# A change to a kernel

A Trainium2 kernel in raw Bass. Each change is traced through the code before it is run; then its result is given, and at the end why.

## The inputs

From the reference program:

~~~python
D_MODEL = 1024
BATCH = 1
SEQ = 1024
DEPTH = 1
CHUNK = 64
D_MIX = D_MODEL
D_A = D_MIX // 2
H_A = 4
C_A = D_A // H_A
MIX_BLOCK = 128
D_B = D_MIX - D_A
HEAD_DIM = 64
H_B = D_B // HEAD_DIM
KV_B = 2
GQA = H_B // KV_B
WINDOW = 128
WIN_CHUNKS = WINDOW // CHUNK
N_BUCKETS = 32
MAX_DISTANCE = 128
IN_WIDTH = 2 * D_A + D_B + 2 * KV_B * HEAD_DIM
D_FF = -(-8 * D_MODEL // (3 * 256)) * 256
EPS = 1e-6
NEG = -1e30
kernel_name = "hybrid_sgu_swa_sink_t5_trunk"
_drawn_inputs = setup_inputs
def setup_inputs(seed: int = 0) -> dict:
    key = jax.random.key(seed)
    ks = jax.random.split(key, 18)
    f32 = jnp.float32
    nrm = lambda k, shape, s: jax.random.normal(k, shape, f32) * s
    return {
        "x": nrm(ks[0], (BATCH, SEQ, D_MODEL), 1.0),
        "mix_norm_g": 1.0 + nrm(ks[1], (DEPTH, D_MODEL), 0.05),
        "w_in": nrm(ks[2], (DEPTH, D_MODEL, IN_WIDTH), D_MODEL ** -0.5),
        "sgu_ln_g": 1.0 + nrm(ks[3], (DEPTH, D_A), 0.05),
        "sgu_ln_b": nrm(ks[4], (DEPTH, D_A), 0.02),
        "sgu_w": nrm(ks[5], (DEPTH, H_A, MIX_BLOCK, MIX_BLOCK), MIX_BLOCK ** -0.5),
        "sgu_b": 1.0 + nrm(ks[6], (DEPTH, H_A, MIX_BLOCK), 0.1),
        "sinks": nrm(ks[7], (DEPTH, H_B), 0.5),
        "rel_bias": nrm(ks[8], (N_BUCKETS, H_B), 0.5),
        "group_norm_g": 1.0 + nrm(ks[9], (DEPTH, D_MIX), 0.05),
        "w_out": nrm(ks[10], (DEPTH, D_MIX, D_MODEL), D_MIX ** -0.5),
        "ffn_norm_g": 1.0 + nrm(ks[11], (DEPTH, D_MODEL), 0.05),
        "w_gate": nrm(ks[12], (DEPTH, D_MODEL, D_FF), D_MODEL ** -0.5),
        "w_up": nrm(ks[13], (DEPTH, D_MODEL, D_FF), D_MODEL ** -0.5),
        "w_down": nrm(ks[14], (DEPTH, D_FF, D_MODEL), D_FF ** -0.5),
        "final_norm_g": 1.0 + nrm(ks[15], (D_MODEL,), 0.05),
    }
def setup_inputs(seed=0):
    import zlib
    import numpy as np
    out = dict(_drawn_inputs(seed))
    spreads = {}
    factors = {'sgu_ln_g': 11.454, 'sgu_ln_b': 27.865, 'sinks': 46.696, 'sgu_b': 3.105}
    for name, (base, spread) in spreads.items():
        noise = np.random.default_rng([zlib.crc32(name.encode()), seed]).standard_normal(out[name].shape)
        drawn = base * np.exp(spread * noise) if base else spread * noise
        out[name] = __import__('jax').numpy.asarray(drawn.astype(out[name].dtype))
    for name, factor in factors.items():
        out[name] = (out[name] * factor).astype(out[name].dtype)
    return out
~~~

## The kernel

This version passes the check below. Parts that the changes do not touch are left out, as marked.

~~~python
import concourse.bass as bass
from concourse import mybir
from contextlib import ExitStack
def bucket_runs(chunk, window, n_buckets, max_distance):
    nb = n_buckets // 2
    exact = nb // 2
    assert max_distance == exact * 2 ** ((nb - exact) // 2)
    def bucket(rel):
        n = abs(rel)
        far = n if n < exact else min(exact + (n * n // (exact * exact)).bit_length() - 1, nb - 1)
        return (nb if rel > 0 else 0) + far
    runs = []
    for at, rel in enumerate(range(1 - window, chunk)):
# ... lines 14 to 18 left out
def hybrid_trunk_layer(nc, x, mix_norm_g, w_in, sgu_ln_g, sgu_ln_b, sgu_w, sgu_b, sinks, rel_bias,
# ... lines 20 to 22 left out
    P = 128
# ... lines 24 to 36 left out
    FT = w_gate.shape[1] // P
    IT = FT // 2
# ... lines 39 to 45 left out
    def at(name, kb, shape, dtype=F32):
        n = 4
        for s in shape[1:]:
            n *= s
        offset = BASE + int(kb * 1024)
        assert offset + n <= nc.sbuf_usable_end, name
        return nc.alloc_sbuf_tensor_at(name, shape, dtype, offset=offset)
# ... lines 53 to 63 left out
    raw = [at(f"raw{s}", 160 + 4 * s, [P, D]) for s in range(2)]
    vn = at("vn", 168, [P, T, DA])
    mix_gB = at("mix_gB", 184, [P, D])
    bsB = at("bsB", 188, [P, HA, P])
    sgu_raw = at("sgu_raw", 190, [P, HA, P])
    u_sb = at("u_sb", 184, [P, C])
    ya_raw = [at(f"ya_raw{s}", 186 + 2 * s, [P, C]) for s in range(2)]
    ya_sq = at("ya_sq", 190, [P, HT, P])
    kT, vT = at("kT", 192, [P, CH + ROWS]), at("vT", 196.25, [P, CH + ROWS])
    ident = at("ident", 200.5, [P, P])
    small = at("small", 201, [P, 256])
    sgu_wT, Bc = at("sgu_wT", 202, [P, HA, P]), at("Bc", 204, [P, HA, P])
    NV = K + 2 * HA
    vecs, ones = at("vecs", 206, [NV, P]), at("ones", 206.5, [P, P])
    qT = [at("qT0", 168, [P, NCH // 2, G, CH]), at("qT1", 0, [P, NCH // 2, G, CH])]
    Vz = at("Vz", 176, [P, NCH, 3, DH])
    bias = at("bias", 188, [P, KV, 2, WIN])
    S = at("S", 8, [P, KV, 2, 2, WIN])
    pT = at("pT", 12, [P, 2, C])
    yb = [at(f"yb{s}", 16 + 4 * s, [P, 2, G, P], F32R) for s in range(2)]
    yb_raw = at("yb_raw", 24, [P, G, P])
    ya = at("ya", 96, [P, T, 2, HA, P], F32R)
    woA_hi, woA_lo = at("woA_hi", 64, [P, HA, D], F32R), at("woA_lo", 80, [P, HA, D], F32R)
    woB_hi, woB_lo = at("woB_hi", 32, [P, G, D], F32R), at("woB_lo", 48, [P, G, D], F32R)
    woB_raw = [at(f"woB_raw{j}", 144 + 4 * j, [P, D]) for j in range(4)]
    xr = [at(f"xr{s}", a, [P, D]) for s, a in enumerate((160, 164, 26))]
    x2n = at("x2n", 196.25, [P, D])
    ffn_gB = at("ffn_gB", 202, [P, D])
    x2_sq_last = at("x2_sq_last", 16, [P, D])
    QT = HT
    B11 = at("B11", 128, [P, QT, 2, 4, P], F32R)
    B21 = at("B21", 144, [P, QT, 2, 4, P], F32R)
    T14_raw, T14_lo = at("T14_raw", 96, [P, QT, 2, 4, P]), at("T14_lo", 96, [P, QT, 2, 4, P], F32R)
    T23_raw, T23_lo = at("T23_raw", 112, [P, QT, 2, 4, P]), at("T23_lo", 112, [P, QT, 2, 4, P], F32R)
    B22_raw, B22_lo = at("B22_raw", 0, [P, QT, 4, P]), at("B22_lo", 0, [P, QT, 4, P], F32R)
    COMBO_RAW = {"T1": T14_raw[:, :, 0], "T4": T14_raw[:, :, 1], "T2": T23_raw[:, :, 0], "T3": T23_raw[:, :, 1], "B22": B22_raw[:]}
    COMBO_LO = {"T1": T14_lo[:, :, 0], "T4": T14_lo[:, :, 1], "T2": T23_lo[:, :, 0], "T3": T23_lo[:, :, 1], "B22": B22_lo[:]}
    COMBO_HI = {n: at(n + "_hi", a, [P, QT, 4, P], F32R)[:] for n, a in (("T2", 8), ("T1", 16), ("T3", 32), ("T4", 40), ("B22", 48))}
    COMBO_HI.update(B11=B11[:, :, 0], B21=B21[:, :, 0])
    COMBO_LO.update(B11=B11[:, :, 1], B21=B21[:, :, 1])
    LO_AT = {"P1": (168, 172), "P2": (176, 180), "P3": (184, 186), "P4": (88, 92), "P5": (72, 76), "P6": (64, 68), "P7": (80, 84)}
    HI_AT = {"P1": (170, 174), "P2": (178, 182), "P3": (202, 204), "P4": (90, 94), "P5": (74, 78), "P6": (66, 70), "P7": (82, 86)}
    w_r = {(p, m): at(f"{p}_raw{m}", LO_AT[p][m], [P, 4, P]) for p in LO_AT for m in range(2)}
    w_l = {(p, m): at(f"{p}_lo{m}", LO_AT[p][m], [P, 4, P], F32R) for p in LO_AT for m in range(2)}
# ... lines 108 to 114 stand in the diff
    Q1, Q2, Q4 = at("Q1", 196.25, [P, C]), at("Q2", 198.25, [P, C]), at("Q4", 160, [P, C])
    WQ = C // 2
    wd = at("wd", 162, [P, 4, WQ])
    SLOTS_AT = (128, 136, 144, 152, 64, 72, 80, 112, 120, 88, 96, 104)
    NSLOT = len(SLOTS_AT)
    ra = [at(f"ra{n}", a, [P, C]) for n, a in enumerate(SLOTS_AT)]
    ra_lo = [at(f"ra_lo{n}", a, [P, C], F32R) for n, a in enumerate(SLOTS_AT)]
    ra_hi = [at(f"ra_hi{n}", a + 2, [P, C], F32R) for n, a in enumerate(SLOTS_AT)]
    rb = [at(f"rb{n}", a + 4, [P, C]) for n, a in enumerate(SLOTS_AT)]
    rb_lo = [at(f"rb_lo{n}", a + 4, [P, C], F32R) for n, a in enumerate(SLOTS_AT)]
    rb_hi = [at(f"rb_hi{n}", a + 6, [P, C], F32R) for n, a in enumerate(SLOTS_AT)]
    Y = at("Y", 32, [P, T, D])
    fin_g = at("fin_g", 168, [P, D])
    junk = at("junk", 172, [P, D])
    c0 = [0]
    def cols(n):
        c0[0] += n
        assert c0[0] <= 256
        return small[:, c0[0] - n:c0[0]]
    gains = cols(NV)
    grp_g, ln_g, ln_b = gains[:, 0:K], gains[:, K:K + HA], gains[:, K + HA:NV]
    ssq_x, ms_x, rstd_x = cols(T), cols(T), cols(T)
    st_v, mv_v, ms_v, rstd_v = cols(6), cols(2 * T), cols(T), cols(T)
    ssq_ya, ssqA, msA, rA = cols(HA * T), cols(T), cols(T), cols(T)
    ssqB, msB, rB = cols(T), cols(T), cols(T)
    sinks_rep, neg_sink = cols(HB), cols(HB)
    smax, neg_m, sink_d, den, sink_e, den_all, rden = (cols(HB) for _ in range(7))
    minus_half = cols(T)
    late = at("late", 207, [P, 64])
    ssq2, ms2, rstd2 = late[:, 0:T], late[:, T:2 * T], late[:, 2 * T:3 * T]
    ssq_f, ms_f, rstd_f = late[:, 3 * T:4 * T], late[:, 4 * T:5 * T], late[:, 5 * T:6 * T]
    ssq_h, ms_h = late[:, 6 * T:6 * T + HT], late[:, 6 * T + HT:7 * T]
    bias_dram = nc.dram_tensor("bias_by_offset", [CH, HB, KW], F32, kind="Internal")
    x2_dram = nc.dram_tensor("x2_rows", [T, P, D], F32, kind="Internal")
    a_dram = {n: nc.dram_tensor(f"act_{n}", [IT, P, C], F32, kind="Internal") for n in ("A11", "A12", "A22", "S1", "S2", "S3", "S4")}
    wT_dram = nc.dram_tensor("w_down_T", [IT, 4, P, C], F32, kind="Internal")
    xt = x.rearrange("(t p) d -> t p d", p=P)
    ot = out.rearrange("(t p) d -> t p d", p=P)
    w_in_k = w_in.rearrange("(k p) n -> p k n", p=P)
    w_gate_k = w_gate.rearrange("(k p) n -> p k n", p=P)
    w_up_k = w_up.rearrange("(k p) n -> p k n", p=P)
    w_gu = (w_gate_k, w_up_k)
    w_down_f = w_down.rearrange("(f p) n -> f p n", p=P)
    COL = {"k": 2 * DA + HB * DH, "v": 2 * DA + HB * DH + KV * DH}
    ITEMS = ["k", "v", "u0", "u1", "u2", "u3", "A0", "A1", "A2", "q0", "A3", "q1", "q2", "q3"]
    SLOT = {"k": 0, "v": 1, "u0": 2, "u1": 3, "u2": 0, "u3": 1, "q0": 2, "q1": 3, "q2": 0, "q3": 1}
    UNITS = [(c, h) for c in ("k", "v", "u0", "u1", "u2", "u3") for h in range(2)]
    UNITS += [(f"q{t}", h) for h in range(2) for t in range(G)]
    FREE = {"u2": 2, "u3": 4, "q0": 6, "q1": 8, "q2": 10, "q3": 12}
    NI, NU0, NQ0, NQ1 = len(ITEMS), 4, 12, 16
    NU = len(UNITS)
    PR = ("P1", "P2", "P6", "P5", "P7", "P3", "P4")
    OPENS = ("P1", "P2", "P5")
    ROWS_OF = {"P1": "B11", "P2": "B21", "P3": "B22", "P4": "T4", "P5": "T1", "P6": "T2", "P7": "T3"}
# ... lines 169 to 175 stand in the diff
        return OUT.index((r, n)) + 1
    H2_BANK = {(r, kh): 2 if r >= T - 2 and kh else 7 for r in range(T) for kh in range(2)}
    COMBOS = ("T1", "T3", "B22", "T4")
    BANK_A = ((3, 4), (2, 7))
    BANK_B, BANK_C = (5, 6), (0, 1)
    DOWN_BANK = {"P1": (2, 7, 5, 6), "P2": (3, 4, 0, 1)}
    DOWN_BANK.update(P6=DOWN_BANK["P1"], P7=DOWN_BANK["P1"], P4=DOWN_BANK["P1"], P5=DOWN_BANK["P2"], P3=DOWN_BANK["P2"])
    DOWN_A = {"P1": "A11", "P2": "A12", "P3": "S4", "P4": "A22", "P5": "S1", "P6": "S2", "P7": "S3"}
    DOWN_T = {"P5": 1, "P6": 3, "P7": 0, "P4": 2}
    DOWN_W = {"P1": (0, 0), "P2": (1, 0), "P3": (1, 1)}
    DOWN_Y = {"P1": (0, 0), "P2": (0, 0), "P6": (0, 1), "P5": (HT, 1), "P7": (HT, 1), "P3": (0, 1), "P4": (HT, 0)}
    STEPS = [(p, j) for p in PR for j in range(IT)]
    NSTEP = len(STEPS)
    AHEAD = 5
# ... lines 190 to 196 stand in the diff
        return NP * i + IDX[p, m] + 1
    WARM = 30
    STORES = [[slice(0, D)]] * (T - 1) + [[slice(0, C), slice(C, D)]]
    with ExitStack() as ctx:
        ps = ctx.enter_context(nc.psum_tensor("ps", [P, 8, C], F32))
        def sem(name):
            return ctx.enter_context(nc.semaphore(name))
        ident_set, ident_ready, consts_ready, zero_ready = (sem(n) for n in ("ident_set", "ident_ready", "consts_ready", "zero_ready"))
        mixg_in, rel_in, setup_in, ffng_in, fin_in = (
            sem(n) for n in ("mixg_in", "rel_in", "setup_in", "ffng_in", "fin_in"))
        bias_out, bias_in, rel_built = sem("bias_out"), sem("bias_in"), sem("rel_built")
        setup_T, gains_ready, wT_copied, wT_ready, rowsum_done, Bc_ready, sinks_ready = (
            sem(n) for n in ("setup_T", "gains_ready", "wT_copied", "wT_ready", "rowsum_done", "Bc_ready", "sinks_ready"))
        x_in = [sem(f"x_in{s}") for s in range(3)]
        x_sq, x_mse, x_rstd, xn_ready, hT_T, hT_hi_ready, hT_ready = (
            sem(n) for n in ("x_sq", "x_mse", "x_rstd", "xn_ready", "hT_T", "hT_hi_ready", "hT_ready"))
        wv_in = [sem(f"wv_in{j}") for j in range(4)]
        wv_hi_ready, wv_split = sem("wv_hi_ready"), sem("wv_split")
        va_done, v_ready, v_bn, v_stats, v_mse, v_rstd, vn_ready = (
            sem(n) for n in ("va_done", "v_ready", "v_bn", "v_stats", "v_mse", "v_rstd", "vn_ready"))
        raw_in = [sem(f"raw_in{s}") for s in range(2)]
        item_hi, item_split, unit_done, unit_out = (sem(n) for n in ("item_hi", "item_split", "unit_done", "unit_out"))
        mix_done, ya_mixed, ya_mul, ya_hi_ready, ya_ready, ya_T, ya_squared, ya_summed, ssqA_ready, msA_ready, rA_ready = (
            sem(n) for n in ("mix_done", "ya_mixed", "ya_mul", "ya_hi_ready", "ya_ready", "ya_T", "ya_squared", "ya_summed",
                             "ssqA_ready", "msA_ready", "rA_ready"))
        Vz_zero, vwin_T, vwin_ready = sem("Vz_zero"), sem("vwin_T"), sem("vwin_ready")
        logits_done, s_added, s_max, negm_ready, sinkd_ready, p_ready, sinke_ready, den_ready, rden_ready, pn_ready = (
            sem(n) for n in ("logits_done", "s_added", "s_max", "negm_ready", "sinkd_ready", "p_ready", "sinke_ready",
                             "den_ready", "rden_ready", "pn_ready"))
        p_T, pT_ready, pv_done, ybraw_ready, yb_hi_ready, yb_ready, yb_T, yb_squared, msB_ready, rB_ready = (
            sem(n) for n in ("p_T", "pT_ready", "pv_done", "ybraw_ready", "yb_hi_ready", "yb_ready", "yb_T", "yb_squared",
                             "msB_ready", "rB_ready"))
        woB_in = [sem(f"woB_in{j}") for j in range(4)]
        woB_hi_ready, woB_split = sem("woB_hi_ready"), sem("woB_split")
        xr_in = [sem(f"xr_in{s}") for s in range(3)]
        x2_stored = [sem(f"x2_stored{s}") for s in range(3)]
        out_done, out_added, x2_sq, ms2_ready, rstd2_ready, x2n_ready, h2_T, h2_hi_ready, h2_ready = (
            sem(n) for n in ("out_done", "out_added", "x2_sq", "ms2_ready", "rstd2_ready", "x2n_ready", "h2_T",
                             "h2_hi_ready", "h2_ready"))
        A11_in, A12_in, A2_in = ([sem(f"{n}_in{m}") for m in range(2)] for n in ("A11", "A12", "A2"))
        w_hi_ready, w_split, w_summed = sem("w_hi_ready"), sem("w_split"), sem("w_summed")
        T2_raw, T4_raw, combo_raw, combo_hi, combo_ready = (sem(n) for n in ("T2_raw", "T4_raw", "combo_raw", "combo_hi", "combo_ready"))
        prod_done, copied, c_summed, silu_done, a_ready, a_summed = (
            sem(n) for n in ("prod_done", "copied", "c_summed", "silu_done", "a_ready", "a_summed"))
# ... lines 241 to 250 left out
        def _(sp):
# ... lines 252 to 307 left out
            for i in range(2):
                sp.dma_start(xr[i][:], xt[i]).then_inc(xr_in[i], 16)
            sp.wait_ge(unit_done, NQ1)
            sp.dma_start(xr[2][:], xt[2]).then_inc(xr_in[2], 16)
            sp.wait_ge(unit_done, NQ1 + 2)
            for t in range(G):
                for g in range(KV):
                    row = DA + (g * G + t) * DH
                    sp.dma_start(woB_raw[t][g * DH:(g + 1) * DH, :], w_out[row:row + DH, :]).then_inc(woB_in[t], 16)
            def weights(i, block, m, extra=False):
                kh, f = {"A11": (0, 0), "A12": (1, 0), "A21": (0, 1), "A22": (1, 1)}[block]
                src = w_gu[m][:, 4 * kh:4 * kh + 4, (2 * i + f) * P:(2 * i + f + 1) * P]
                if extra:
                    sp.dma_start(A11x[m][:], src).then_inc(A12_in[m], 16)
                elif block == "A11":
                    if i:
                        sp.wait_ge(prod_done, done_at(i - 1, "P1", m))
                    sp.dma_start(w_r["P1", m][:], src).then_inc(A11_in[m], 16)
                elif block == "A12":
                    if i:
                        sp.wait_ge(prod_done, done_at(i - 1, "P2", m))
                    sp.dma_start(w_r["P2", m][:], src).then_inc(A12_in[m], 16)
                elif block == "A21":
                    if i:
                        sp.wait_ge(w_summed, summed_at(i - 1, "S3", m))
                    sp.dma_start(A21s[m][:], src).then_inc(A2_in[m], 16)
                else:
                    if i:
                        sp.wait_ge(w_split, split_at(i - 1, "P4", m))
                    sp.dma_start(A22s[m][:], src).then_inc(A2_in[m], 16)
            for r in range(T):
                sp.wait_ge(out_added, out_at(r, 3))
                sp.dma_start(x2_dram.ap()[r], xr[r % 3][:]).then_inc(x2_stored[r % 3], 16)
                if r + 3 < T:
                    sp.wait_ge(x2_stored[r % 3], 16 * (r // 3 + 1))
                    sp.wait_ge(x2n_ready, r + 1)
                    sp.dma_start(xr[r % 3][:], xt[r + 3]).then_inc(xr_in[r % 3], 16)
                if r == 3:
                    sp.wait_ge(logits_done, HT)
                    for m in range(2):
                        weights(0, "A11", m)
                if r == 5:
                    sp.wait_ge(logits_done, T)
                    sp.wait_ge(s_added, 2 * T + 1)
                    for m in range(2):
# ... lines 353 to 358 stand in the diff
            def a_store(i, n):
                if n == "A11":
                    sp.wait_ge(a_ready, 4 * i + 1)
                    sp.dma_start(a_dram[n].ap()[i], U1[i % 2][:]).then_inc(A11_out[i % 2], 16)
                elif n == "A22":
                    sp.wait_ge(a_ready, 4 * i + 2)
                    sp.dma_start(a_dram[n].ap()[i], U5[:]).then_inc(A22_out, 16)
                elif n == "A12":
                    sp.wait_ge(a_ready, 4 * i + 4)
                    sp.dma_start(a_dram[n].ap()[i], U4[:]).then_inc(A12_S_out, 16)
                elif n == "S1":
                    sp.wait_ge(a_summed, 4 * i + 1)
                    sp.dma_start(a_dram[n].ap()[i], Q1[:]).then_inc(A12_S_out, 16)
                elif n == "S2":
                    sp.wait_ge(a_summed, 4 * i + 2)
                    sp.dma_start(a_dram[n].ap()[i], Q2[:]).then_inc(A12_S_out, 16)
                elif n == "S3":
                    sp.wait_ge(a_summed, 4 * i + 3)
                    sp.dma_start(a_dram[n].ap()[i], U2[:]).then_inc(A12_S_out, 16)
                else:
                    sp.wait_ge(a_summed, 4 * i + 4)
                    sp.dma_start(a_dram[n].ap()[i], Q4[:]).then_inc(A12_S_out, 16)
            def wd_load(n):
                i, q = n // 2, n % 2
                if n:
                    sp.wait_ge(wd_out, 16 * n)
                for f in range(2):
                    src = w_down_f[2 * i + f].rearrange("p (h n) -> p h n", h=2)[:, :, q * WQ:(q + 1) * WQ]
                    sp.dma_start(wd[:, 2 * f:2 * f + 2, :], src).then_inc(wd_in, 16)
            def wd_store(n):
                i, q = n // 2, n % 2
                sp.wait_ge(wd_summed, 4 * n + 4)
                dst = wT_dram.ap()[i].rearrange("t p n -> p t n")[:, :, q * WQ:(q + 1) * WQ]
                sp.dma_start(dst, wd[:]).then_inc(wd_out, 16)
            def step_load(s):
                p, j = STEPS[s]
                n = s % NSLOT
                if s >= NSLOT:
                    sp.wait_ge(step_done, s - NSLOT + 1)
                sp.dma_start(ra[n][:], a_dram[DOWN_A[p]].ap()[j]).then_inc(step_in[n], 16)
                if p in DOWN_W:
                    f, h = DOWN_W[p]
                    src = w_down_f[2 * j + f][:, h * C:(h + 1) * C]
                else:
                    src = wT_dram.ap()[j, DOWN_T[p]]
                sp.dma_start(rb[n][:], src).then_inc(step_in[n], 16)
            sp.wait_ge(x2_stored[0], 48)
            sp.wait_ge(x2_stored[1], 48)
            sp.wait_ge(x2n_ready, T)
            for i in range(IT):
                last = i == IT - 1
# ... lines 410 to 417 left out
                if i:
                    for n in ("A12", "S1", "S2", "S3", "S4"):
# ... lines 420 to 433 left out
                if last:
                    sp.wait_ge(A11_out[0], 16 * (IT // 2 + 1))
                    sp.wait_ge(A11_out[1], 16 * (IT // 2))
                    sp.wait_ge(prod_done, done_at(i, "P2", 1))
# ... lines 438 to 446 left out
            sp.wait_ge(prod_done, done_at(IT - 1, "P7", 1))
            for n in (6, 7, 8):
                step_load(n)
            sp.wait_ge(prod_done, done_at(IT - 1, "P4", 1))
            for n in ("A12", "S1", "S2", "S3", "S4"):
                a_store(IT - 1, n)
            for n in (9, 10):
                step_load(n)
            sp.wait_ge(A12_S_out, 80 * IT)
            step_load(11)
            sp.wait_ge(x2_stored[2], 32)
            sp.wait_ge(A22_out, 16 * IT)
            for s in range(NSLOT, NSTEP):
                if s == 2 * IT:
                    sp.wait_ge(wd_out, 16 * 2 * IT)
# ... lines 462 to 475 left out
        def _(pool):
# ... lines 477 to 494 left out
            x_root(0)
            nc.gpsimd.memset(ones[:], 1.0).then_inc(zero_ready, 1)
            nc.gpsimd.memset(kT[:, 0:CH], 0.0).then_inc(zero_ready, 1)
            nc.gpsimd.memset(vT[:, 0:CH], 0.0).then_inc(zero_ready, 1)
            x_root(1)
            x_root(2)
            pool.wait_ge(rel_in, 16)
            runs = bucket_runs(CH, WIN, NBUCK, 128)
            for n, (b, lo, hi) in enumerate(runs):
                last = nc.gpsimd.tensor_copy(by_offset[:, :, lo:hi],
                                             rel_rep[:, b, :].unsqueeze(2).to_broadcast([CH, HB, hi - lo]))
                if n == len(runs) // 2:
                    v_root(0)
                    x_root(3)
            last.then_inc(rel_built, 1)
            for r in range(1, T):
                v_root(r)
                if r + 3 < T:
                    x_root(r + 3)
            pool.wait_ge(ssqA_ready, 1)
            root(ssqA, msA, rA, DA, msA_ready, rA_ready, 1)
            pool.wait_ge(mix_done, 2 * HA)
            pool.wait_ge(ya_T, 2 * HA)
            pool.wait_ge(ya_ready, 2 * HA)
            nc.gpsimd.memset(Vz[:, :, 1, :], 0.0).then_inc(Vz_zero, 1)
            def w_sum(i, n, m):
                sub = nc.gpsimd.tensor_tensor
                if n == "S1":
                    pool.wait_ge(A2_in[m], 32 * (i + 1))
                    if i:
                        pool.wait_ge(prod_done, done_at(i - 1, "P5", m))
                    sub(w_r["P5", m][:], A21s[m][:], A22s[m][:], ALU.add).then_inc(w_summed, 1)
                elif n == "S2":
                    if i:
                        pool.wait_ge(A11_in[m], 16 * (i + 1))
                        pool.wait_ge(prod_done, done_at(i - 1, "P6", m))
                    else:
                        pool.wait_ge(A12_in[m], 32)
                    pool.wait_ge(w_summed, summed_at(i, "S1", m))
                    sub(w_r["P6", m][:], w_r["P5", m][:], (w_r["P1", m] if i else A11x[m])[:], ALU.subtract).then_inc(w_summed, 1)
                elif n == "S3":
                    if i:
                        pool.wait_ge(prod_done, done_at(i - 1, "P7", m))
                    sub(w_r["P7", m][:], (w_r["P1", m] if i else A11x[m])[:], A21s[m][:], ALU.subtract).then_inc(w_summed, 1)
                else:
# ... lines 540 to 547 stand in the diff
                pool.wait_ge(yb_squared, r + 1)
# ... lines 549 to 560 stand in the diff
                pool.wait_ge(wd_in, 32 * (q + 1))
                for d, x, y in ((1, 1, 0), (3, 3, 1), (2, 2, 3), (0, 3, 0)):
                    nc.gpsimd.tensor_tensor(wd[:, d, :], wd[:, x, :], wd[:, y, :], ALU.subtract).then_inc(wd_summed, 1)
                    n += 1
                    pool.wait_ge(wd_summed, n)
            def a_sums(i):
                pool.wait_ge(a_ready, 4 * i + 3)
                if i:
                    pool.wait_ge(A12_S_out, 80 * i)
                nc.gpsimd.tensor_tensor(Q1[:], U2[:], U5[:], ALU.add).then_inc(a_summed, 1)
                if i:
                    pool.wait_ge(A12_S_out, 80 * i)
                pool.wait_ge(a_summed, 4 * i + 1)
                nc.gpsimd.tensor_tensor(Q2[:], Q1[:], U1[i % 2][:], ALU.subtract).then_inc(a_summed, 1)
                nc.gpsimd.tensor_tensor(U2[:], U1[i % 2][:], U2[:], ALU.subtract).then_inc(a_summed, 1)
                if i:
                    pool.wait_ge(A12_S_out, 80 * i)
# ... lines 578 to 584 stand in the diff
            for i in range(IT):
# ... lines 586 to 592 stand in the diff
                a_sums(i)
            for r in range(HT):
                pool.wait_ge(ssq_ready, r + 1)
                root(ssq_f[:, r:r + 1], ms_f[:, r:r + 1], rstd_f[:, r:r + 1], D, fin_mse, fin_rstd, r + 1)
            pool.wait_ge(half_sq, HT)
            nc.gpsimd.tensor_scalar(ms_h, ssq_h, 1.0 / D, EPS, ALU.mult, ALU.add).then_inc(half_mse, 1)
            pool.wait_ge(half_mse, 1)
            for r in range(HT, T):
                pool.wait_ge(ssq_ready, r + 1)
                nc.gpsimd.tensor_scalar(ms_f[:, r:r + 1], ssq_f[:, r:r + 1], 1.0 / D, ms_h[:, r - HT:r - HT + 1], ALU.mult, ALU.add).then_inc(fin_mse, 1)
                pool.wait_ge(fin_mse, r + 1)
                nc.gpsimd.tensor_tensor(rstd_f[:, r:r + 1], ms_f[:, r:r + 1], minus_half[:, 0:1], ALU.pow).then_inc(fin_rstd, 1)
        @block.tensor
        def _(pe):
            mm = nc.tensor.matmul
            def split_mm(dst, lhs, rhs, start, stop, onto=False):
                mm(dst, lhs[0], rhs[0], start=start, stop=False, skip_group_check=onto)
                mm(dst, lhs[0], rhs[1], start=False, stop=False, skip_group_check=onto)
                return mm(dst, lhs[1], rhs[0], start=False, stop=stop, skip_group_check=onto)
            def rows_T(r):
                pe.wait_ge(xn_ready, r + 1)
                if r >= 1:
                    pe.wait_ge(hT_ready, 2 * r)
                for half in range(2):
                    for k in range(4):
                        a = (4 * half + k) * P
                        last = nc.tensor.transpose(ps[:, 6 + half, k * P:(k + 1) * P], xn[r % 2][:, a:a + P], ident[:])
                    last.then_inc(hT_T, 1)
            def gate_rows(r, ks):
                rows = slice((r % HT) * P, (r % HT + 1) * P)
                for k in ks:
                    if k == 0:
                        pe.wait_ge(hT_ready, 2 * r + 1)
                        if r >= 2:
                            pe.wait_ge(v_ready, r - 1)
                    if k == 4:
                        pe.wait_ge(hT_ready, 2 * r + 2)
                    if r == 0 and k % 2 == 0:
                        pe.wait_ge(wv_split, k // 2 + 1)
                    last = split_mm(ps[:, r % 2, :], (hT_hi[r // HT][:, k, rows], hT_lo[r // HT][:, k, rows]),
                                    (wv_hi[:, k], wv_lo[:, k]), k == 0, k == K - 1)
                return last
            pe.wait_ge(ident_ready, 1)
            for n in range(WARM):
                nc.tensor.transpose(ps[:, 0, 0:P], ident[:], ident[:])
# ... lines 638 to 654 left out
            def unit(j):
                c, half = UNITS[j]
                pe.wait_ge(item_split, ITEMS.index(c) + 1)
# ... lines 658 to 779 left out
            def h2_transposed(r, kh):
                pe.wait_ge(x2n_ready, r + 1)
# ... lines 782 to 818 left out
            def product(i, p, m):
                pe.wait_ge(w_split, split_at(i, p, m))
                if i == 0:
                    if p in ("P1", "P2"):
                        pe.wait_ge(h2_ready, 2 * HT)
                    else:
                        pe.wait_ge(combo_ready, HT + ("P6", "P5", "P7", "P3", "P4").index(p))
# ... lines 826 to 834 left out
                elif p == "P2":
# ... lines 836 to 850 left out
                elif p == "P3":
# ... lines 852 to 860 left out
            for i in range(IT):
# ... lines 862 to 872 left out
            for s in range(NSTEP - IT):
                p, j = STEPS[s]
                pe.wait_ge(step_split, s + 1)
                if j == 0:
                    if p == "P2":
                        pe.wait_ge(a_ready, 4 * IT)
                        pe.wait_ge(c_summed, 6 * IT)
                    if p not in ("P1", "P2"):
                        pe.wait_ge(y_added, HT * (PR.index(p) - 1))
                for n in range(HT):
                    last = down_tile(s, n, j == 0 and p in OPENS, j == IT - 1)
                    if n == HT - 1:
                        last.then_inc(step_done, 1)
                    elif j == IT - 1:
                        last.then_inc(prod_out, 1)
            for n in range(HT):
                for s in range(NSTEP - IT, NSTEP):
                    if n == 0:
                        pe.wait_ge(step_split, s + 1)
                        if s == NSTEP - IT:
# ... lines 893 to 896 left out
        def _(act_e):
# ... lines 898 to 918 left out
            def item(c):
                n = ITEMS.index(c)
# ... lines 921 to 1060 left out
            def combo_to_hi(n):
                act_e.wait_ge(out_done, 4 * T)
                act_e.wait_ge(h2_ready, 2 * T)
                actv(COMBO_HI[n].rearrange("p t k n -> p t (k n)"), COMBO_RAW[n].rearrange("p t k n -> p t (k n)"), ACT.Copy).then_inc(combo_hi, 1)
            def weight_hi(i, p, m):
                if p == "P1":
                    act_e.wait_ge(A11_in[m], 16 * (i + 1))
                elif p == "P2":
                    act_e.wait_ge(A12_in[m], 16 * (i + 2))
                elif p == "P4":
                    act_e.wait_ge(A2_in[m], 32 * (i + 1))
                    if i:
                        act_e.wait_ge(prod_done, done_at(i - 1, "P4", m))
                    else:
                        act_e.wait_ge(out_done, out_at(T - 1, 1))
                else:
                    act_e.wait_ge(w_summed, summed_at(i, {"P5": "S1", "P6": "S2", "P7": "S3", "P3": "S4"}[p], m))
                    if i == 0 and p == "P3":
                        act_e.wait_ge(x2n_ready, T)
                src = A22s[m] if p == "P4" else w_r[p, m]
                actv(w_h[p, m][:], src[:], ACT.Copy).then_inc(w_hi_ready, 1)
            evict(NQ1)
            for _half in probabilities(0):
                pass
            evict(NQ1 + 1)
            evict(NQ1 + 2)
            probs_to_sbuf(0, 0)
            evict(NQ1 + 3)
            probs_to_sbuf(0, 1)
            yb_to_sbuf(0)
            for _half in probabilities(1):
                pass
            woB_piece(0)
            yb_square(0)
            woB_piece(1)
            woB_piece(2)
            for r in range(T):
                if r + 1 < T:
                    probs_to_sbuf(r + 1, 0)
                if r == 0:
                    woB_piece(3)
                if r:
                    x2_square(r - 1)
                if r + 1 < T:
                    probs_to_sbuf(r + 1, 1)
# ... lines 1106 to 1119 stand in the diff
                    weight_hi(0, "P1", 0)
                    weight_hi(0, "P1", 1)
                if r == T - 2:
                    T2_hi(0)
                    T2_hi(1)
            weight_hi(0, "P2", 0)
            weight_hi(0, "P2", 1)
            x2_square(T - 1)
            def copy_product(i, n):
                p, m = (("P1", 0), ("P1", 1), ("P6", 0), ("P6", 1), ("P5", 0), ("P5", 1))[n]
                act_e.wait_ge(prod_done, done_at(i, p, m))
                if i == 0 and n == 0:
                    act_e.wait_ge(out_done, 4 * T)
                if n == 0:
                    dst = G1
                    if i:
                        act_e.wait_ge(a_ready, 4 * i - 3)
                elif n == 1:
                    dst = U1[i % 2]
                    if i >= 2:
                        act_e.wait_ge(A11_out[i % 2], 16 * (i // 2))
                        act_e.wait_ge(a_summed, 4 * (i - 2) + 3)
                    if i == 1:
                        act_e.wait_ge(yb_T, T)
                elif n == 2:
                    dst = G2
                    if i:
                        act_e.wait_ge(a_ready, 4 * i - 1)
                elif n == 3:
                    dst = U2
                    if i:
                        act_e.wait_ge(A12_S_out, 80 * i)
                elif n == 4:
                    dst = G5
                    if i:
                        act_e.wait_ge(a_ready, 4 * i)
                else:
                    dst = U5
                    if i:
                        act_e.wait_ge(A22_out, 16 * i)
                        act_e.wait_ge(a_summed, 4 * i - 3)
                    else:
                        act_e.wait_ge(w_summed, summed_at(0, "S3", 0))
                actv(dst[:], ps[:, bank(i, p, m), :], ACT.Copy).then_inc(copied, 1)
            def gate_silu(i, n):
# ... lines 1165 to 1177 left out
            for i in range(IT):
                nxt = i + 1 if i + 1 < IT else None
# ... lines 1180 to 1207 left out
                weight_hi(i, "P3", 0)
                weight_hi(i, "P3", 1)
# ... lines 1210 to 1214 left out
                if nxt:
# ... lines 1216 to 1218 left out
                    weight_hi(nxt, "P2", 0)
                    gate_silu(i, 3)
                    weight_hi(nxt, "P2", 1)
# ... lines 1222 to 1243 left out
            for r in range(HT, T):
                act_e.wait_ge(y_added, HT * (len(PR) - 3) + r + 1 - HT)
                if r == HT:
                    act_e.wait_ge(prod_done, NP * IT)
# ... lines 1248 to 1254 left out
        def _(dve):
# ... lines 1256 to 1280 left out
            def item(c):
                n = ITEMS.index(c)
# ... lines 1283 to 1422 left out
            def norm_x2(r):
# ... lines 1424 to 1428 left out
                stt(x2n[:], xr[r % 3][:], rstd2[:, r:r + 1], ffn_gB[:], ALU.mult, ALU.mult).then_inc(x2n_ready, 1)
# ... lines 1430 to 1454 left out
            def combo_to_lo(n):
                c = "p t k n -> p t (k n)"
                dve.wait_ge(combo_hi, HT + COMBOS.index(n) + 1)
                tt(COMBO_LO[n].rearrange(c), COMBO_RAW[n].rearrange(c), COMBO_HI[n].rearrange(c).bitcast(F32), ALU.subtract).then_inc(combo_ready, 1)
            def weight_lo(i, p, m):
                dve.wait_ge(w_hi_ready, split_at(i, p, m))
                if p == "P1" and i:
                    dve.wait_ge(w_summed, summed_at(i, "S3", m))
                elif p == "P2":
                    dve.wait_ge(w_summed, summed_at(i, "S4", m))
                elif p == "P5":
                    dve.wait_ge(w_summed, summed_at(i, "S2", m))
                elif p == "P6":
                    dve.wait_ge(w_summed, summed_at(i, "S4", m))
                src = A22s[m] if p == "P4" else w_r[p, m]
                tt(w_l[p, m][:], src[:], w_h[p, m][:].bitcast(F32), ALU.subtract).then_inc(w_split, 1)
            add_bias(0)
            maxima(0)
            normal_probs(0)
            add_bias(1)
            maxima(1)
            yb_lo(0)
            add_out(0, 0)
            normal_probs(1)
            add_out(0, 1)
            add_out(1, 0)
            woB_piece(0)
            woB_piece(1)
            for r in range(T):
                if r:
                    norm_x2(r - 1)
                if r and r + 1 < T:
                    add_out(r + 1, 0)
                if r + 2 < T:
                    add_bias(r + 2)
                    maxima(r + 2)
                if r == 0:
                    woB_piece(2)
                    woB_piece(3)
                if r + 1 < T:
                    add_out(r + 1, 1)
                    if r:
                        h2_lo(r - 1, 0)
                    yb_lo(r + 1)
                    if r:
                        h2_lo(r - 1, 1)
                add_out(r, 2)
                if r + 2 < T:
                    normal_probs(r + 2)
                if r == T - 3:
                    weight_lo(0, "P1", 0)
                    weight_lo(0, "P1", 1)
                if r == T - 2:
                    T2_to_lo(0)
# ... lines 1509 to 1517 stand in the diff
            def sum_product(i, n):
                g, m = n // 2, n % 2
                dst = ((G1, U1[i % 2]), (G5, U5), (G2, U2))[g][m]
                p = ("P2", "P7", "P3")[g]
                dve.wait_ge(prod_done, done_at(i, p, m))
                dve.wait_ge(copied, 6 * i + (1, 5, 3)[g] + m)
                tt(dst[:], ps[:, bank(i, p, m), :], dst[:], ALU.add).then_inc(c_summed, 1)
            def gate(i, n):
                dve.wait_ge(silu_done, 4 * i + n + 1)
                if n < 3:
                    u = (U1[i % 2], U5, U2)[n]
                    dve.wait_ge(c_summed, 6 * i + 2 * n + 2)
                    tt(u[:], (G1, G5, G2)[n][:], u[:], ALU.mult).then_inc(a_ready, 1)
                else:
                    dve.wait_ge(prod_done, done_at(i, "P4", 1))
                    if i:
                        dve.wait_ge(A12_S_out, 80 * i)
                        dve.wait_ge(a_summed, 4 * i)
                    else:
                        dve.wait_ge(w_summed, summed_at(0, "S3", 1))
                    tt(U4[:], ps[:, bank(i, "P4", 1), :], G5[:], ALU.mult).then_inc(a_ready, 1)
            def step_to_lo(s):
                n = s % NSLOT
                dve.wait_ge(step_hi, 2 * s + 1)
                tt(ra_lo[n][:], ra[n][:], ra_hi[n][:].bitcast(F32), ALU.subtract).then_inc(a_low, 1)
                dve.wait_ge(step_hi, 2 * s + 2)
                tt(rb_lo[n][:], rb[n][:], rb_hi[n][:].bitcast(F32), ALU.subtract).then_inc(step_split, 1)
            for i in range(IT):
                nxt = i + 1 if i + 1 < IT else None
                if i == 0:
                    h2_lo(T - 1, 0)
                    h2_lo(T - 1, 1)
                    T2_to_lo(HT - 1)
                    weight_lo(i, "P6", 1)
                weight_lo(i, "P4", 0)
                weight_lo(i, "P4", 1)
                weight_lo(i, "P5", 0)
                sum_product(i, 0)
                weight_lo(i, "P5", 1)
                if i == 0:
                    combo_to_lo("T1")
                sum_product(i, 1)
                gate(i, 0)
                weight_lo(i, "P7", 0)
                weight_lo(i, "P7", 1)
                if i == 0:
                    combo_to_lo("T3")
                weight_lo(i, "P3", 0)
                weight_lo(i, "P3", 1)
# ... lines 1567 to 1573 left out
                if nxt:
                    weight_lo(nxt, "P1", 0)
                    sum_product(i, 4)
                    weight_lo(nxt, "P1", 1)
                    sum_product(i, 5)
                    gate(i, 2)
                    weight_lo(nxt, "P2", 0)
                    weight_lo(nxt, "P2", 1)
                    weight_lo(nxt, "P6", 0)
                    gate(i, 3)
                    weight_lo(nxt, "P6", 1)
# ... lines 1585 to 1593 left out
            def add_product(q, n):
# ... lines 1595 to 1599 left out
                else:
                    dve.wait_ge(step_done, IT * (q + 1))
# ... lines 1602 to 1612 left out
            for s in range(4, NSTEP):
                step_to_lo(s)
                q = (s - AHEAD) // IT
                if (s - AHEAD) % IT == 0 and 0 < q < len(PR) - 1:
# ... lines 1617 to 1647 left out
~~~

## The check

Each version is built for the chip and then run in the instruction-level simulator with its race detector on. The run must end, and the outputs must be finite and agree with the reference within bounds. A version can fail by a data race, a semaphore race, a deadlock, NaN or inf, wrong values, a read of memory that it has not written, or a refusal by the build. The simulator fills memory that was never written with NaN and refuses most reads of bytes that still belong to an earlier tile.

## Change 1, to the kernel above

~~~diff
--- before.py
+++ after.py
@@ -108,7 +108,7 @@
     w_h = {(p, m): at(f"{p}_hi{m}", HI_AT[p][m], [P, 4, P], F32R) for p in LO_AT for m in range(2)}
     A21s = [at(f"A21s{m}", 188 + 2 * m, [P, 4, P]) for m in range(2)]
     A22s = [at(f"A22s{m}", 192 + 2 * m, [P, 4, P]) for m in range(2)]
-    A11x = [at(f"A11x{m}", LO_AT["P3"][m], [P, 4, P]) for m in range(2)]
+    A11x = [at(f"A11x{m}", 26 + 2 * m, [P, 4, P]) for m in range(2)]
     G1, G2, G5 = at("G1", 56, [P, C]), at("G2", 58, [P, C]), at("G5", 60, [P, C])
     U1 = [at("U1a", 62, [P, C]), at("U1b", 24, [P, C])]
     U2, U5, U4 = at("U2", 30, [P, C]), at("U5", 26, [P, C]), at("U4", 28, [P, C])
@@ -169,7 +169,7 @@
     IDX = {(p, m): 2 * n + m for n, p in enumerate(PR) for m in range(2)}
     NP = 2 * len(PR)
     PREP = [(p, m) for p in ("P1", "P2", "P6", "P4", "P5", "P7", "P3") for m in range(2)]
-    SUMS = [(n, m) for n in ("S1", "S2", "S3", "S4") for m in range(2)]
+    SUMS = [[(n, m) for n in order for m in range(2)] for order in [("S1", "S2", "S4", "S3")] + [("S1", "S2", "S3", "S4")] * (IT - 1)]
     WD_AT = [[], [0, 1, 2], [3, 4, 5]] + [[2 * i, 2 * i + 1] for i in range(3, IT)]
     OUT = [(0, 0), (0, 1)] + [u for r in range(T - 1) for u in ((r + 1, 0), (r + 1, 1), (r, 2), (r, 3))] + [(T - 1, 2), (T - 1, 3)]
     def out_at(r, n):
@@ -190,7 +190,7 @@
     def bank(i, p, m):
         return BANK_A[i % 2][m] if p in ("P1", "P6", "P7", "P4") else BANK_B[m] if p == "P2" else BANK_C[m]
     def summed_at(i, n, m):
-        return len(SUMS) * i + SUMS.index((n, m)) + 1
+        return 8 * i + SUMS[i].index((n, m)) + 1
     def split_at(i, p, m):
         return NP * i + PREP.index((p, m)) + 1
     def done_at(i, p, m):
@@ -353,6 +353,8 @@
                         weights(0, "A21", m)
                         weights(0, "A22", m)
                     sp.wait_ge(pv_done, T)
+                    sp.wait_ge(x2_stored[2], 32)
+                    sp.wait_ge(x2n_ready, 6)
                     for m in range(2):
                         weights(0, "A11", m, extra=True)
                         weights(0, "A12", m)
@@ -540,8 +542,6 @@
                     pool.wait_ge(A12_in[m], 16 * (i + 2))
                     if i:
                         pool.wait_ge(prod_done, done_at(i - 1, "P3", m))
-                    else:
-                        pool.wait_ge(w_summed, summed_at(i, "S3", m))
                     pool.wait_ge(w_summed, summed_at(i, "S2", m))
                     sub(w_r["P3", m][:], w_r["P2", m][:], w_r["P6", m][:], ALU.subtract).then_inc(w_summed, 1)
             for r in range(T):
@@ -549,12 +549,12 @@
                 root(ssqB[:, r:r + 1], msB[:, r:r + 1], rB[:, r:r + 1], DA, msB_ready, rB_ready, r + 1)
                 if r == T - 1:
                     pool.wait_ge(out_done, out_at(T - 1, 1))
-                    for n, m in SUMS[:3]:
+                    for n, m in SUMS[0][:3]:
                         w_sum(0, n, m)
                 if r >= 1:
                     pool.wait_ge(x2_sq, r)
                     root(ssq2[:, r - 1:r], ms2[:, r - 1:r], rstd2[:, r - 1:r], D, ms2_ready, rstd2_ready, r)
-            for n, m in SUMS[3:5]:
+            for n, m in SUMS[0][3:5]:
                 w_sum(0, n, m)
             def wd_sums(q):
                 n = 4 * q
@@ -578,7 +578,7 @@
                 pool.wait_ge(a_ready, 4 * i + 4)
                 pool.wait_ge(a_summed, 4 * i + 2)
                 nc.gpsimd.tensor_tensor(Q4[:], U4[:], Q2[:], ALU.subtract).then_inc(a_summed, 1)
-            for n, m in SUMS[5:]:
+            for n, m in SUMS[0][5:]:
                 w_sum(0, n, m)
             pool.wait_ge(x2_sq, T)
             root(ssq2[:, T - 1:T], ms2[:, T - 1:T], rstd2[:, T - 1:T], D, ms2_ready, rstd2_ready, T)
@@ -586,7 +586,7 @@
                 for q in WD_AT[i][:2]:
                     wd_sums(q)
                 if i + 1 < IT:
-                    for n, m in SUMS:
+                    for n, m in SUMS[i + 1]:
                         w_sum(i + 1, n, m)
                 for q in WD_AT[i][2:]:
                     wd_sums(q)
@@ -1106,14 +1106,14 @@
                     if r:
                         h2_split(r - 1, 0)
                 exps = probabilities(r + 2) if r + 2 < T else None
-                if exps and r:
+                if exps:
                     next(exps)
                 if r + 1 < T:
                     yb_to_sbuf(r + 1)
                     if r:
                         h2_split(r - 1, 1)
-                for _half in exps or ():
-                    pass
+                if exps:
+                    next(exps)
                 if r + 1 < T:
                     yb_square(r + 1)
                 if r == T - 3:
@@ -1509,9 +1509,9 @@
                     T2_to_lo(1)
                 add_out(r, 3)
             weight_lo(0, "P2", 0)
-            weight_lo(0, "P2", 1)
             h2_lo(T - 2, 0)
             norm_x2(T - 1)
+            weight_lo(0, "P2", 1)
             h2_lo(T - 2, 1)
             T2_to_lo(2)
             weight_lo(0, "P6", 0)
~~~

### Trace

1. The hunks, in order.
 - `A11x` moves from `LO_AT["P3"]` (184, 186 KiB) to 26 and 28 KiB.
 - `SUMS` becomes a list per `i`; item 0 has order S1, S2, S4, S3.
 - `summed_at` uses the nested list.
 - SP at r == 5 adds waits on `x2_stored[2]` at 32 and `x2n_ready` at 6.
 - Pool's S4 at i = 0 loses its wait on S3.
 - Pool slices become `SUMS[0][:3]`, `[3:5]`, `[5:]`, and `SUMS[i + 1]`.
 - ACT takes the first half of `probabilities(r + 2)` before `yb_to_sbuf(r + 1)` at r = 0 too; the trailing loop becomes one `next`.
 - DVE moves `weight_lo(0, "P2", 1)` behind `h2_lo(T - 2, 0)` and `norm_x2(T - 1)`.

2. Index arithmetic. D_FF = 2816, so FT = 22 and IT = 11; T = 8. `SUMS` has 1 + 10 = 11 entries of 8 pairs. At i = 0: S1 gives 1, 2; S2 gives 3, 4; S4 gives 5, 6; S3 gives 7, 8. At i = 1: S1 9, 10; S3 13, 14; S4 15, 16. At i = 10: 81 to 88. The slices yield (S1,0) (S1,1) (S2,0), then (S2,1) (S4,0), then (S4,1) (S3,0) (S3,1): all eight, once, in counted order.

3. Who holds 26 to 30 KiB? `[P, 4, P]` is 2048 bytes, so `A11x` fills exactly that range. `xr[2]` starts at 26 and is 4 KiB. `yb_raw` is 24 to 26, `yb` ends at 24, T1_hi is 16 to 24, `U2` is 30 to 32 and `woB_hi` starts at 32. `U5` is at 26, `U4` at 28. The real neighbours are `xr[2]` before and `U5`, `U4` after.

4. Can the `A11x` load hit a live `xr[2]`? Rows 2 and 5 use it; row 8 does not exist. The load at r = 5 follows the store of row 5. `x2_stored[2]` reaches 32 only when both stores are complete, so the DMA read is over. DVE's read is `stt(x2n[:], xr[r % 3][:], ...)`, whose sixth increment is row 5. That norm needs `rstd2`, which pool computes after `x2_sq` reaches 6, so ACT's square of row 5 is finished. All readers of the slot are behind the two waits.

5. Do those waits stall SP for ever? `x2n_ready` 6 comes from `norm_x2(5)` at DVE r = 6. It needs pool's root for row 5, issued in pool r = 6, before the first `w_sum` at r = 7. Loads of rows 6 and 7 were issued at SP r = 3 and 4. P1 raw was loaded at r = 3, so ACT and DVE P1 work at r = 5 does not wait on SP. First consumers of the late loads are ACT's P2 and pool's S1/S2 at r = 7 or later. No cycle appears.

6. Are `A11x` reads ordered behind its load? `weights(..., extra=True)` and the A12 load each add 16 to `A12_in[m]`; pool's S2 waits 32, the full total. The Trainium skill's DMA page warns that partial counts on a shared semaphore prove nothing; here 32 is everything issued so far. The next A12 load waits for `prod_done`, after this use. S3 comes later on pool and reads the same bytes. Its other input, `A21s[m]`, was covered by S1's wait for 32.

7. Can `U5` or `U4` overwrite `A11x` early? The i = 0 copy to `U5` waits `summed_at(0, "S3", 0)` = 7, and by then S2,0 and S3,0 have read 26 to 28. The `U4` gate waits for 8, covering S3,1 on 28 to 30. These waits follow the new numbering.

8. S4 without the S3 wait. S4 writes `w_r["P3", m]` at 184 and 186; `A11x` no longer lives there. `Vz` is 16 × 3 × 64 × 4 = 12288 bytes, 176 to 188 KiB, so it does. S4 waits `A12_in[m]` at 32, whose loads SP issued after `pv_done` T; the PE reads of `Vz` are past. The inputs P2 and P6 are covered by `A12_in` and by S2's 3 or 4.

9. In-place low halves under the new order. P2 and P6 lows wait S4 (5 or 6), after S4's reads. The P5 low waits S2. P7's high waits S3 (7, 8), and its low waits the high. P3's high waits 5 or 6. The P1 low at i = 0 needs nothing, as S2 and S3 use `A11x`. For i ≥ 1 the order is the old one, so P1's wait on S3 still covers S2. SP's A21 reload at i = 1 waits 7 or 8, after both S1 and S3 read. A22's reload waits the P4 split, behind P2's low and thus behind S1. No alias remains open.

10. P7's earlier bytes: S3 writes 80 and 84, formerly `woA_lo`; pool passed `out_done` at out_at(T - 1, 1) before any sum, in both orders.

11. DVE's move. Split increments remain P1, P2,0, P2,1, P6, so the `split_at` values hold. Can `norm_x2(7)` wait on something behind it? It needs pool's root for row 7, after all eight sums. Those sums wait on DMA and on each other, never on `w_split`. Root also needs `x2_sq` 8, which ACT gives after the two P2 highs, needing only `A12_in`, and DVE's `add_out(7, 3)` is already issued. `w_hi_ready` for P2,1 has no dependence on the moved low.

12. ACT at r = 0. `probabilities(2)` first half now precedes `yb_to_sbuf(1)`. DVE issues `add_bias(2)` and `maxima(2)` before `woB_piece(2)`, `add_out(1, 1)` and `yb_lo(1)`, so the maxima do not sit behind that ACT work on DVE. The PE order for logits 2 is left out; for r ≥ 1 the same interleaving is printed.

13. Two `next` calls. If the generator yields after each of two halves, both bodies run, and nothing is dropped unless code follows the last yield. With a single yield the second call would raise StopIteration. The body is left out; `for _half in probabilities(0)` reads as one yield per half, and printed lines show no fault.

14. Weighing. The riskiest new access is the `A11x` DMA onto `xr[2]`, closed by `sp.wait_ge(x2n_ready, 6)` with `sp.wait_ge(x2_stored[2], 32)`. The later reuse is closed by the S3 waits on `U5` and `U4`. The residue is the unseen generator and PE order at r = 0. The forecast is a pass.

Verdict before the run: it passes the check (chance of passing: 87 in 100).

### Result

The version passed the check.

## Why change 1 passed

A near version deadlocked:

~~~text
DeadlockException: Deadlock detected!
simulate(): machine quiescent with 14 timeline(s) still parked — deadlock:
  Core 0: PL waits for an instruction of its own.
  Core 0: PL is stuck at I-1264 (EventSemaphore, just before kernel.py:548): w_summed (Sem211) is 4 and must be >= 7. PL I-1265 (TensorTensor, kernel.py:548) would add 1, but comes 1 instruction after this wait, on the same engine; 83 more instructions would add to it.
  Core 0: PE is stuck at I-3666 (EventSemaphore, just before kernel.py:792): x2n_ready (Sem199) is 7 and 
~~~

From that version to this one:

~~~diff
--- before.py
+++ after.py
@@ -543,6 +543,4 @@
                     if i:
                         pool.wait_ge(prod_done, done_at(i - 1, "P3", m))
-                    else:
-                        pool.wait_ge(w_summed, summed_at(i, "S3", m))
                     pool.wait_ge(w_summed, summed_at(i, "S2", m))
                     sub(w_r["P3", m][:], w_r["P2", m][:], w_r["P6", m][:], ALU.subtract).then_inc(w_summed, 1)
~~~

The place most likely to break is Pool's first S4. With item 0 in the order S1, S2, S4, S3, `summed_at(0, "S3", 0)` is 7, while S4 for m = 0 makes the fifth increment. The near version still made S4 wait for that 7 in its `else` branch. The message shows it exactly: `w_summed` is 4 and must be at least 7, and the next TensorTensor on the same engine would add 1. Its 83 further increments are the three left at i = 0 plus 10 × 8, all behind the same wait. PE then stands at `x2n_ready` 7, likely because the root for row 7 follows the sums on Pool.

This version drops the branch. The only wait on `w_summed` that S4 keeps is `pool.wait_ge(w_summed, summed_at(i, "S2", m))`, for 3 or 4, and those increments are issued ahead of S4.

The dropped wait protected `A11x` when it shared P3's bytes at 184 and 186: S3 had to read before S4 wrote. `A11x` now lies at 26 and 28, so S4 overwrites nothing S3 reads. In the passing kernel S3 stood before S4, so the wait could be met.

The rule comes from the code and the message: an engine's in-order stream cannot wait for an increment that it issues later.

The trace in hindsight. The forecast was right. Steps 2 and 8 decide it: the eight sums run in counted order, and S4's write no longer meets `A11x`. Step 8 treats only the memory side; no step says that the old wait for 7 would have locked Pool at 4.

Step 5 is false in part: "First consumers of the late loads are ACT's P2 and pool's S1/S2". S1 waits `A2_in`, whose loads are issued before the added waits; the late ones are `A11x` and A12, which S2, S3, S4 and ACT's P2 use.

Step 13's two yields were a guess, and steps 10 and 12 leaned on left-out PE lines. The pass settles these doubts for the simulator; a chip run is not run.

To carry over. When a change reorders numbered increments on one engine, recompute each wait's target and check that the engine issues that increment before the wait; then check that a dropped wait guards no shared bytes.
